# A change to a kernel

A Trainium2 kernel in Tile. Each change is traced through the code before it is run; then its result is given, and at the end why.

## The inputs

From the reference program:

~~~python
D_MODEL = 1024
BATCH = 1
SEQ = 256
DEPTH = 2
DEC_BATCH = 1
DEC_SEQ = 256
PAST_LEN = 128
HY_WIDTH = D_MODEL // 2
HY_ORDER = 2
FILT_EMB = 33
FILT_BANDS = (FILT_EMB - 1) // 2
FILT_HIDDEN = 64
DECAY_TARGET = 1e-2
FAST_DECAY_PCT = 0.3
SLOW_DECAY_PCT = 1.5
N_DIR = 2
HEAD_DIM = 64
N_Q_HEADS = (D_MODEL // 2) // HEAD_DIM
N_KV_HEADS = 2
GQA_GROUP = N_Q_HEADS // N_KV_HEADS
WINDOW = 128
BLOCK = 128
ROPE_THETA = 10000.0
ATTN_WIDTH = N_Q_HEADS * HEAD_DIM
KV_WIDTH = N_KV_HEADS * HEAD_DIM
HY_COLS = (HY_ORDER + 1) * HY_WIDTH
IN_COLS = HY_COLS + ATTN_WIDTH + 2 * KV_WIDTH + 2 * D_MODEL
SPLITS = (HY_COLS, HY_COLS + ATTN_WIDTH, HY_COLS + ATTN_WIDTH + KV_WIDTH,
          HY_COLS + ATTN_WIDTH + 2 * KV_WIDTH, HY_COLS + ATTN_WIDTH + 2 * KV_WIDTH + D_MODEL)
PEER_HEADS = 8
N_KEYS = 128
N_EXPERTS = N_KEYS * N_KEYS
PEER_TOPK = 16
PEER_QDIM = 256
PEER_HALF = PEER_QDIM // 2
PEER_CHUNK = 128
EPS = 1e-6
kernel_name = "hybrid_hyena_swa_peer_encoder"
~~~

The reference program's inputs, by name, type and shape:

~~~text
x_prompt: float32 [1, 256, 1024]
x_sample: float32 [1, 256, 1024]
c_prompt: float32 [1, 1024]
c_sample: float32 [1, 1024]
w_mod: float32 [2, 1024, 6144]
b_mod: float32 [2, 6144]
g_norm1: float32 [2, 1024]
g_norm2: float32 [2, 1024]
w_in: float32 [2, 1024, 4352]
conv_w: float32 [2, 3, 1536]
conv_b: float32 [2, 1536]
f_w1: float32 [2, 33, 64]
f_b1: float32 [2, 64]
f_freq: float32 [2, 64]
f_w2: float32 [2, 64, 64]
f_b2: float32 [2, 64]
f_w3: float32 [2, 64, 2048]
f_bias: float32 [2, 2, 512]
q_gain: float32 [2, 64]
k_gain: float32 [2, 64]
sink: float32 [2, 8]
w_pa: float32 [2, 512, 1024]
w_pb: float32 [2, 512, 1024]
w_out: float32 [2, 1024, 1024]
peer_wq: float32 [2, 1024, 2048]
peer_k1: float32 [2, 128, 128]
peer_k2: float32 [2, 128, 128]
peer_u: float32 [2, 16384, 1024]
peer_v: float32 [2, 16384, 1024]
~~~

## The kernel

This version passes the check below. Parts that the changes do not touch are left out, as marked.

~~~python
import math
from contextlib import ExitStack
import numpy as np
import concourse.bass as bass
import concourse.tile as tile
from concourse import mybir
from concourse._compat import with_exitstack
import concourse._compat as _compat
def _warn_once_fixed(msg, *args, **kwargs):
    pass
_compat.warn_once_per_call_stack = _warn_once_fixed
_compat.log.warn_once_per_call_stack = _warn_once_fixed
# ... lines 13 to 15 left out
RIGHT = 'right'
F16 = mybir.dt.float16
U32 = mybir.dt.uint32
AF = mybir.ActivationFunctionType
OP = mybir.AluOpType
# ... lines 21 to 23 left out
L = 2
T = 512
TS = 256
NT = 4
TD = 384
ND = TD // 16
VG = 8
# ... lines 31 to 37 stand in the diff
HYW = 512
NH = 8
TOPK = 16
# ... lines 41 to 50 left out
(C_BMOD, C_G1, C_G2, C_CW, C_CB, C_FB, C_QG, C_KG, C_FB1, C_FF, C_FB2, C_SINK, N_COLS) = (
    0, 48, 56, 64, 100, 112, 120, 121, 122, 123, 124, 125, 133)
@with_exitstack
def trunk(ctx, tc, xT, cT, c_rows, w_mod0, w_modT, cols, w_in, f_w1, f_w2, f_w3, w_pab, w_out, w_q, k12, u_tab, v_tab, u_rows,
          c_mat, c_zt, c_dec, c_dft, c_idft, c_rope, c_mask, yT):
    nc = tc.nc
    E = ctx.enter_context
    pers = E(tc.tile_pool(name="pers", bufs=1))
    wp = E(tc.tile_pool(name="wp", bufs=2))
# ... lines 60 to 70 stand in the diff
        gates_ = [[(w_in, l, 19 + 2 * i, N_IN), (w_in, l, 20 + 2 * i, N_IN)] for i in range(KD)]
        for i in range(4):
            order += gates_[i]
        for i in range(KD):
            order += [(w_pab, l, i, KD)] + (gates_[i + 4] if i + 4 < KD else [])
# ... lines 76 to 82 stand in the diff
    def load_next():
        src, l, i, n = order[st["load"]]
        r = wp.tile([128, 1024], F32, name="wraw", bufs=LOADS + 1)
        raw[st["load"]] = r
# ... lines 87 to 90 left out
        src, l, i, n = order[j]
# ... lines 92 to 98 left out
    def weight(src, l, i):
        j = st["use"]
        assert order[j][0].tensor.name == src.tensor.name and order[j][1:3] == (l, i), (order[j], i)
        while st["prep"] < min(len(order), j + PREPS + 1):
            prep_next()
        st["use"] += 1
        return ready.pop(j)
    def mm3(out, a, b, first, last):
        nc.tensor.matmul(out, lhsT=a[0], rhs=b[1], start=first, stop=False)
        nc.tensor.matmul(out, lhsT=a[0], rhs=b[0], start=False, stop=False)
        nc.tensor.matmul(out, lhsT=a[1], rhs=b[0], start=False, stop=last)
    def mm3_chunk(out, w, rhs, k0=0, k1=KD, n=T):
        for k in range(k0, k1):
            mm3(out, (w[0][:, k * 128:(k + 1) * 128], w[1][:, k * 128:(k + 1) * 128]),
                (rhs[0][:, k - k0, :n], rhs[1][:, k - k0, :n]), k == k0, k == k1 - 1)
# ... lines 114 to 116 left out
        nc.vector.tensor_scalar(m, src, scale, EPS, op0=OP.mult, op1=OP.add)
# ... lines 118 to 124 left out
    def run_all(gen):
        for _ in gen:
            pass
    def pull(gen, budget):
        while gen is not None and budget > 0:
            c = next(gen, None)
            if c is None:
                return None
# ... lines 133 to 152 stand in the diff
    gain = [pers.tile([128, 2, KD, 2], F32, name=f"gain{l}") for l in range(L)]
# ... lines 154 to 201 stand in the diff
        k = pool.tile([64, TS], F32, name="sk")
        nc.vector.tensor_scalar(k, a, INV2PI, MAGIC, op0=OP.mult, op1=OP.add)
        nc.vector.tensor_scalar(k, k, -MAGIC, None, op0=OP.add)
        for c in (PI2_A, PI2_B, PI2_C):
# ... lines 206 to 264 stand in the diff
                nc.vector.tensor_copy(ssum[:, t:t + 1], pt[t][:, 0:1])
            r = np_.tile([128, NT], F32, name="r")
            rsqrt(np_, r, ssum, 1.0 / D, "r")
            rb = bank([128, T], "rb")
            for t in range(NT):
# ... lines 270 to 300 stand in the diff
                return p
            def conv(i):
                p = proj(7 + i).rearrange("p (s t) -> p s t", s=2)
                o = hy[:, i, :].rearrange("p (s t) -> p s t", s=2)
                cw = [col[l][:, C_CW + 12 * j + i:C_CW + 12 * j + i + 1] for j in range(3)]
                nc.scalar.activation(o, p, AF.Identity, bias=col[l][:, C_CB + i:C_CB + i + 1], scale=cw[1])
                nc.vector.scalar_tensor_tensor(o[:, :, 1:], p[:, :, :TS - 1], cw[0], o[:, :, 1:],
# ... lines 308 to 324 stand in the diff
                for j in range(2):
                    p = proj(19 + 2 * i + j)
# ... lines 327 to 340 stand in the diff
                for i in range(4):
                    split(yaH[:, i, :], yaL[:, i, :], hy[:, i, :])
                for i in range(KD):
                    w = weight(w_pab, l, i)
                    sg = sgs.pop(i)
                    for j, y in ((1, (ybH, ybL)), (0, (yaH, yaL))):
                        p = bank([128, T], "pab")
                        mm3_chunk(p, w, y, 4 * j, 4 * j + 4)
                        nc.vector.tensor_mul(sg[j], sg[j], p)
# ... lines 350 to 364 stand in the diff
            if a < b:
                nc.vector.scalar_tensor_tensor(x[:, i, a:b], p[:, a - t0:b - t0], modc[l][:, at + i, s:s + 1],
                                               x[:, i, a:b], op0=OP.mult, op1=OP.add)
    def attention(l, ap, proj, yb):
# ... lines 369 to 375 left out
        pss = bank([128, NT, 6, 2], "qss")
        for n, i in enumerate((4, 5, 0, 1, 2, 3)):
            p = proj(n)
            sq = ap.tile([128, T], F32, name="qsq", bufs=2)
            nc.scalar.activation(sq, p, AF.Square)
# ... lines 381 to 387 stand in the diff
        nc.scalar.copy(vT, p)
        r = ap.tile([128, NT, 6, 2], F32, name="rq")
        rsqrt(ap, r, pss, 1.0 / 64, "rq")
# ... lines 391 to 402 left out
            rs = ap.tile([128, 2, TS], F32, name="rs", bufs=2)
# ... lines 404 to 432 left out
            es = ap.tile([128, NH], F32, name="es", bufs=2)
# ... lines 434 to 458 left out
                pt = ap.tile([128, 2, 2, 128], F32, name="pt", bufs=2)
# ... lines 460 to 467 left out
        for t in range(NT):
            if t + 1 < NT:
                S[t + 1] = soft(t + 1)
# ... lines 471 to 482 stand in the diff
                for c in range(4):
                    nc.tensor.transpose(p[:, c, :], hy[:, c, s * TS + t * 128:s * TS + (t + 1) * 128], ident)
                nc.scalar.copy(u[:, t, :], p.rearrange("p c n -> p (c n)"))
# ... lines 486 to 503 left out
        def inverse(o, s, Y):
            tc_ = slice(s * TS, (s + 1) * TS)
            for c in range(0, 4, 2):
# ... lines 507 to 513 left out
                for i in range(2):
                    fb = col[l][:, C_FB + 4 * o + c + i:C_FB + 4 * o + c + i + 1]
                    nc.vector.scalar_tensor_tensor(cy[:, i, :], hy[:, c + i, tc_], fb, p[:, i, :],
# ... lines 517 to 525 stand in the diff
            Y = []
            for s in range(2):
                Y.append(next(g[s]))
# ... lines 529 to 532 left out
    def top16(src, scr, v, ix):
        nc.vector.max(out=v[:, 0:8], in_=src)
        nc.vector.match_replace(out=scr, in_to_replace=v[:, 0:8], in_values=src, imm_value=NEG_TOP)
# ... lines 536 to 543 stand in the diff
                p = bank([128, NT, 128], "sc")
                for t in range(NT):
                    nc.tensor.matmul(p[:, t, :], lhsT=q[:, t * 128:(t + 1) * 128], rhs=kk[:, j, :],
                                     start=True, stop=True)
                s = qp.tile([128, NT, 128], F32, name="sc", bufs=3)
                nc.scalar.copy(s, p)
                for t in range(NT):
                    scr = qp.tile([128, 128], F32, name="scr", bufs=2)
                    top16(s[:, t, :], scr, val[:, t, j, h, :], ixu[:, t, j, h, :])
            last = None
            for h in range(NH):
                for j in range(2):
                    p = bank([128, T], "q")
                    mm3_chunk(p, weight(w_q, l, 2 * h + j), (hH, hL))
                    q = qp.tile([128, T], F32, name="qT", bufs=2)
                    nc.scalar.copy(q, p)
# ... lines 560 to 565 stand in the diff
        HB = 4
        shp = [128, HB, TOPK, TOPK]
        io16 = iota[:, None, None, 0:TOPK].to_broadcast(shp)
# ... lines 569 to 573 left out
        for at, i0, i1, n in CAND:
# ... lines 575 to 606 left out
                oh = rp.tile(shp, F32, name="oh")
# ... lines 608 to 619 left out
    def route_tiles(l, rp, rb, val, ixu, tiles):
        for t in range(TD // 128):
            while len(tiles) > 1:
                yield 1.0
            eg = rp.tile([128, 3, NH, TOPK], F32, name="eg", bufs=1)
            yield from route(rp, val, ixu, t, eg)
            p = bank([128, 3, 128], "egT")
# ... lines 627 to 651 stand in the diff
            nc.scalar.activation(stg[b][:, :, g * 4:g * 4 + 4].rearrange("p e t -> p t e"), p, AF.Copy,
                                 scale=1.0 / GSCALE)
            if g == 3:
                nc.scalar.dma_start(g_d[l][t * 8 + b], stg.pop(b))
# ... lines 656 to 683 stand in the diff
    def gathered(l, gp, rp, val, ixu, hrow, yrow):
        eg = gp.tile([128, 3, NH, TOPK], F32, name="egl")
        yield from route(rp, val, ixu, NT - 1, eg)
# ... lines 687 to 691 left out
        a = gp.tile([128, 128], F32, name="ga")
        rows = {}
        seq = [(tab, j) for tab in (u_rows, v_rows) for j in range(128)]
        AHEAD = 3
        def fetch(i):
            tab, j = seq[i]
            r = gp.tile([128, D], F32, name="row", bufs=AHEAD + 1)
            nc.gpsimd.indirect_dma_start(out=r[:, :], out_offset=None, in_=tab[:, :],
                                         in_offset=bass.IndirectOffsetOnAxis(ap=idx[:, j:j + 1], axis=0))
            rows[i] = r
        for i in range(AHEAD):
            fetch(i)
        for i, (tab, j) in enumerate(seq):
# ... lines 705 to 712 left out
                    nc.vector.tensor_mul(a[:, c], a[:, c], ef[:, 2, c])
            elif j == 0:
                nc.vector.tensor_scalar(yrow, r, a[:, 0:1], None, op0=OP.mult)
# ... lines 716 to 821 stand in the diff
        nc.sync.dma_start(yT[:, k:k + 2, :], x[:, k:k + 2, :])
def _constants():
    f32 = np.float32
    p = np.arange(128)
    ident = np.eye(128)
    rot = np.zeros((128, 128))
    for m in range(128):
        if m % 64 < 32:
            rot[m + 32, m] = -1.0
        else:
# ... lines 832 to 838 stand in the diff
    ang = (bands * w).astype(f32).astype(np.float64)
    zt = np.zeros((64, TS), f32)
# ... lines 841 to 849 stand in the diff
    dft = np.concatenate([np.cos(th), np.sin(th)], axis=1)
    dft = dft.reshape(2, 128, 512).transpose(1, 0, 2).astype(f32)
    wf = np.where(k == 0, 1.0, 2.0)[:, None] / n
    idft = np.concatenate([np.cos(th) * wf, np.sin(th) * wf], axis=0)
    idft = idft.reshape(4, 128, TS).transpose(1, 0, 2).astype(f32)
    inv = (10000.0 ** (-np.arange(0, 64, 2) / 64.0)).astype(f32)
    ra = (np.arange(TS, dtype=f32)[:, None] * inv[None, :]).astype(f32).astype(np.float64)
# ... lines 857 to 859 left out
    return dict(c_mat=mats, c_zt=zt, c_dec=dec, c_dft=dft, c_idft=idft, c_rope=rope, c_mask=mask)
def _chunks(w):
    l, k, n = w.shape
    return w.reshape(l, k // 128, 128, n // 128, 128).transpose(0, 3, 2, 1, 4).reshape(l, n // 128, 128, k)
def _arrays(a):
    a = {k: np.asarray(v) for k, v in a.items()}
    out = {}
    x = np.concatenate([a["x_prompt"][0], a["x_sample"][0]], axis=0)
    out["xT"] = x.T.reshape(KD, 128, T).transpose(1, 0, 2)
# ... lines 869 to 875 stand in the diff
        w = w.reshape(L, -1, 128)
        cols[:, :, at:at + w.shape[1]] = w.transpose(0, 2, 1)
    put(C_BMOD, a["b_mod"])
# ... lines 879 to 885 left out
    for at, n in ((C_FB1, "f_b1"), (C_FF, "f_freq"), (C_FB2, "f_b2")):
# ... lines 887 to 890 left out
    hy, q, k, v, ga, gb = np.split(w, [1536, 2048, 2176, 2304, 3328], axis=2)
# ... lines 892 to 923 left out
~~~

## The check

Each version is built for the chip and then run in the instruction-level simulator with its race detector on. The run must end, and the outputs must be finite and agree with the reference within bounds. A version can fail by a data race, a semaphore race, a deadlock, NaN or inf, wrong values, a read of memory that it has not written, or a refusal by the build. The simulator fills memory that was never written with NaN and refuses most reads of bytes that still belong to an earlier tile. Tile gives a tile its slot at its first write; tiles of one tag take their slots in the order in which the code first writes them, while other ready work may be reordered; a deadlock over slots is found when the kernel is built.

## Change 1, to the kernel above

~~~diff
--- before.py
+++ after.py
@@ -31,7 +31,9 @@
 NC = 64
 CAND = ((0, 0, 1, 16), (16, 1, 4, 8), (40, 4, 8, 4), (56, 8, 16, 1))
 GSCALE = 32768.0
-GU = 160
+GU = 128
+R0 = 104
+GEND = 101
 GT_RATE = 2.0
 D = 1024
 KD = 8
@@ -60,11 +62,14 @@
     ps = E(tc.tile_pool(name="ps", bufs=8, space=PSUM))
     dp = E(tc.tile_pool(name="dp", bufs=1, space=DRAM))
     v_rows = v_tab.rearrange("l c p n -> (l c p) n")
+    def pool(**kw):
+        return tc.tile_pool(reuse_waits="tile", **kw)
     def bank(shape, name="b"):
         return ps.tile(shape, F32, name=name, tag="b")
     def split(h, lo, src):
         nc.scalar.copy(h, src)
         return nc.vector.tensor_sub(lo, src, h.bitcast(F32))
+    V_ORDER = list(range(R0, 128)) + list(range(R0))
     order = []
     for l in range(L):
         order += [(w_in, l, i, N_IN) for i in range(19)]
@@ -76,7 +81,7 @@
         order += [(w_out, l, i, KD) for i in range(KD)]
         order += [(w_q, l, i, 16) for i in range(16)]
         order += [(u_tab, l, i, 128) for i in range(128)]
-        order += [(v_tab, l, i, 128) for i in range(128)]
+        order += [(v_tab, l, i, 128) for i in V_ORDER]
     st = dict(load=0, prep=0, use=0)
     raw, ready = {}, {}
     LOADS, PREPS = 3, 2
@@ -133,20 +138,12 @@
             budget -= c
         return gen
     x = pers.tile([128, KD, T], F32, name="x")
-    col = []
-    for l in range(L):
-        t = pers.tile([128, N_COLS], F32, name=f"col{l}")
-        nc.sync.dma_start(t, cols[l])
-        col.append(t)
-    for k in range(0, KD, 2):
-        nc.sync.dma_start(x[:, k:k + 2, :], xT[:, k:k + 2, :])
-    mats = pers.tile([128, 5, 128], F32, name="mats")
-    nc.sync.dma_start(mats, c_mat)
-    ident, rotm, blk, iota, ones = (mats[:, i, :] for i in range(5))
+    col = [pers.tile([128, N_COLS], F32, name=f"col{l}") for l in range(L)]
+    mats = pers.tile([128, 388], F32, name="mats")
+    nc.sync.dma_start(col[0], cols[0])
+    ident, rotm, iota = (mats[:, i * 128:(i + 1) * 128] for i in range(3))
+    halves, ones = mats[:, 384:386], mats[:, 386:388]
     iota2 = pers.tile([128, 128, 2], F16, name="iota2")
-    nc.vector.tensor_copy(iota2, iota[:, :, None].to_broadcast([128, 128, 2]))
-    iota16 = pers.tile([128, 128], F16, name="iota16")
-    nc.vector.tensor_copy(iota16, iota)
     hH = pers.tile([128, KD, T], F32R, name="hH")
     hL = pers.tile([128, KD, T], F32R, name="hL")
     modc = [pers.tile([128, 48, 2], F32, name=f"modc{l}") for l in range(L)]
@@ -154,48 +151,38 @@
     flt_d = [[dp.tile([128, 4, HYW], F32, name=f"flt_d{l}{o}") for o in range(2)] for l in range(L)]
     a_d = [dp.tile([128 // VG, 128, VG, TD], F32, name=f"a_d{l}") for l in range(L)]
     g_d = [dp.tile([ND, 128, 128, 16], F32, name=f"g_d{l}") for l in range(L)]
-    def mod_finish(l, part, src):
-        lo, hi = ((0, 16), (16, 48))[part]
-        nc.vector.tensor_add(modc[l][:, lo:hi, :], src,
-                             col[l][:, C_BMOD + lo:C_BMOD + hi, None].to_broadcast([128, hi - lo, 2]))
-        sc0, g0 = ((8, C_G1), (32, C_G2))[part]
-        nc.vector.scalar_tensor_tensor(gain[l][:, part], modc[l][:, sc0:sc0 + 8, :], 1.0,
-                                       col[l][:, g0:g0 + 8, None].to_broadcast([128, 8, 2]),
-                                       op0=OP.add, op1=OP.mult)
-    def modulation_first():
-        with tc.tile_pool(name="m0", bufs=1) as mp:
-            ct = mp.tile([128, KD, 2], F32, name="ct")
-            nc.sync.dma_start(ct, cT)
-            sct = mp.tile([128, KD, 2], F32, name="sct")
-            nc.scalar.activation(sct, ct, AF.Silu)
-            p = bank([128, 16, 2], "mod")
-            for j in list(range(8, 16)) + list(range(8)):
-                w = mp.tile([128, 1024], F32, name="mraw", bufs=8)
-                nc.sync.dma_start(w, w_mod0[j])
-                for k in range(KD):
-                    nc.tensor.matmul(p[:, j, :], lhsT=w[:, k * 128:(k + 1) * 128], rhs=sct[:, k, :],
-                                     start=k == 0, stop=k == KD - 1)
-            mod_finish(0, 0, p)
-    def modulation(l, part, mp, cb):
-        lo, hi = ((0, 16), (16, 48))[part]
-        acc = mp.tile([128, hi - lo, 2], F32, name=f"macc{part}")
+    def mod_finish(l, lo, hi):
+        m = modc[l][:, lo:hi, :]
+        nc.vector.tensor_add(m, m, col[l][:, C_BMOD + lo:C_BMOD + hi, None].to_broadcast([128, hi - lo, 2]))
+        for part, (sc0, g0) in enumerate(((8, C_G1), (32, C_G2))):
+            if lo <= sc0 < hi:
+                nc.vector.scalar_tensor_tensor(gain[l][:, part], modc[l][:, sc0:sc0 + 8, :], 1.0,
+                                               col[l][:, g0:g0 + 8, None].to_broadcast([128, 8, 2]),
+                                               op0=OP.add, op1=OP.mult)
+    def modulation(todo, mp, cb, bufs):
         ws = {}
-        def fetch(j):
-            if j < hi:
-                w = mp.tile([128, 1024], F32, name="mraw", bufs=3)
-                nc.sync.dma_start(w, w_modT[l, j])
-                ws[j] = w
-        fetch(lo)
-        fetch(lo + 1)
-        for j in range(lo, hi):
-            fetch(j + 2)
-            w = ws.pop(j)
+        def fetch(n):
+            if n < len(todo):
+                w = mp.tile([128, 1024], F32, name="mraw", bufs=bufs)
+                nc.sync.dma_start(w, w_modT[todo[n][0], todo[n][1]])
+                ws[n] = w
+        for n in range(bufs - 1):
+            fetch(n)
+        for n, (l, j) in enumerate(todo):
+            fetch(n + bufs - 1)
+            w = ws.pop(n)
             for s in range(2):
                 junk = mp.tile([128, 1024], BF16, name="junk")
                 nc.vector.scalar_tensor_tensor(junk, w, 1.0, cb[:, s, :], op0=OP.mult, op1=OP.mult,
-                                               accum_out=acc[:, j - lo, s:s + 1])
+                                               accum_out=modc[l][:, j, s:s + 1])
+            if j % 8 == 7:
+                mod_finish(l, j - 7, j + 1)
             yield 1
-        mod_finish(l, part, acc)
+    def load_cb(pool):
+        cb = pool.tile([128, 2, D], F32, name="cb")
+        nc.sync.dma_start(cb, c_rows[None].to_broadcast([128, 2, D]))
+        nc.scalar.activation(cb, cb, AF.Silu)
+        return cb
     def sine(pool, out, p, b, f):
         a = pool.tile([64, TS], F32, name="sa")
         nc.vector.tensor_scalar(a, p, b, f, op0=OP.add, op1=OP.mult)
@@ -206,59 +193,68 @@
             nc.vector.scalar_tensor_tensor(a, k, -c, a, op0=OP.mult, op1=OP.add)
         nc.vector.tensor_scalar(a, a, PI_LO, -PI_LO, op0=OP.min, op1=OP.max)
         nc.scalar.activation(out, a, AF.Sin)
-    def filters(l):
-        with tc.tile_pool(name=f"flt{l}", bufs=1) as fp:
-            zt = fp.tile([64, TS], F32, name="zt")
-            nc.sync.dma_start(zt, c_zt)
-            w12 = fp.tile([64, 2, 64], F32, name="w12")
-            nc.sync.dma_start(w12[:, 0, :], f_w1[l])
-            nc.sync.dma_start(w12[:, 1, :], f_w2[l])
-            w3 = fp.tile([64, 4, HYW], F32, name="w3")
-            nc.sync.dma_start(w3, f_w3[l].rearrange("k (j n) -> k j n", j=4))
-            dec = fp.tile([128, 2, 2, HYW], F32, name="dec")
-            nc.sync.dma_start(dec, c_dec)
-            dft = fp.tile([128, 2, 512], F32, name="dftf")
-            nc.sync.dma_start(dft, c_dft)
-            p = bank([64, TS], "fmlp")
-            nc.tensor.matmul(p, lhsT=w12[:, 0, :], rhs=zt, start=True, stop=True)
-            a1 = fp.tile([64, TS], F32, name="a1")
-            sine(fp, a1, p, col[l][0:64, C_FB1:C_FB1 + 1], col[l][0:64, C_FF:C_FF + 1])
-            p = bank([64, TS], "fmlp2")
-            nc.tensor.matmul(p, lhsT=w12[:, 1, :], rhs=a1, start=True, stop=True)
-            a2 = fp.tile([64, TS], F32, name="a2")
-            sine(fp, a2, p, col[l][0:64, C_FB2:C_FB2 + 1], col[l][0:64, C_FF:C_FF + 1])
-            if True:
-                for o in range(2):
-                    e = fp.tile([128, 2, 2, HYW], F32, name="e", bufs=2)
+    def filter_inputs(l, fp):
+        t = dict(zt=fp.tile([64, TS], F32, name="zt"), w12=fp.tile([64, 2, 64], F32, name="w12"),
+                 w3=fp.tile([64, 4, HYW], F32, name="w3"), dec=fp.tile([128, 2, HYW], F32, name="dec"),
+                 dft=fp.tile([128, 2, 512], F32, name="dftf"))
+        nc.sync.dma_start(t["zt"], c_zt)
+        nc.sync.dma_start(t["w12"][:, 0, :], f_w1[l])
+        nc.sync.dma_start(t["w12"][:, 1, :], f_w2[l])
+        nc.sync.dma_start(t["w3"], f_w3[l].rearrange("k (j n) -> k j n", j=4))
+        nc.sync.dma_start(t["dec"], c_dec)
+        nc.sync.dma_start(t["dft"], c_dft)
+        return t
+    def filters(l, fp, t):
+        w12, w3, dec, dft = t["w12"], t["w3"], t["dec"], t["dft"]
+        p = bank([64, TS], "fmlp")
+        nc.tensor.matmul(p, lhsT=w12[:, 0, :], rhs=t["zt"], start=True, stop=True)
+        a1 = fp.tile([64, TS], F32, name="a1")
+        sine(fp, a1, p, col[l][0:64, C_FB1:C_FB1 + 1], col[l][0:64, C_FF:C_FF + 1])
+        yield 1
+        p = bank([64, TS], "fmlp2")
+        nc.tensor.matmul(p, lhsT=w12[:, 1, :], rhs=a1, start=True, stop=True)
+        a2 = fp.tile([64, TS], F32, name="a2")
+        sine(fp, a2, p, col[l][0:64, C_FB2:C_FB2 + 1], col[l][0:64, C_FF:C_FF + 1])
+        yield 1
+        es = []
+        for o in range(2):
+            e = fp.tile([128, 2, 2, HYW], F32, name="e", bufs=2)
+            for t in range(2):
+                hd = []
+                for d in range(2):
+                    p = bank([128, HYW], "fh")
+                    nc.tensor.matmul(p, lhsT=a2[:, t * 128:(t + 1) * 128], rhs=w3[:, 2 * o + d, :],
+                                     start=True, stop=True)
+                    h = fp.tile([128, HYW], F32, name=f"h{d}")
+                    nc.vector.tensor_mul(h, p, dec[:, t, :])
+                    if d == 1 and t == 0:
+                        nc.vector.memset(h[0:1, :], 0.0)
+                    hd.append(h)
+                for s, op in enumerate((OP.add, OP.subtract)):
+                    nc.vector.tensor_tensor(e[:, t, s, :], hd[0], hd[1], op=op)
+                yield 1
+            es.append(e)
+        yield "dft"
+        for o, e in enumerate(es):
+            for s in range(2):
+                fs = fp.tile([128, 2, HYW], F32, name="fst", bufs=2)
+                for f in range(2):
+                    p = bank([128, HYW], "fd")
+                    c0 = s * 256 + f * 128
                     for t in range(2):
-                        hd = []
-                        for d in range(2):
-                            p = bank([128, HYW], "fh")
-                            nc.tensor.matmul(p, lhsT=a2[:, t * 128:(t + 1) * 128], rhs=w3[:, 2 * o + d, :],
-                                             start=True, stop=True)
-                            h = fp.tile([128, HYW], F32, name=f"h{d}", bufs=2)
-                            nc.vector.tensor_mul(h, p, dec[:, d, t, :])
-                            hd.append(h)
-                        for s, op in enumerate((OP.add, OP.subtract)):
-                            nc.vector.tensor_tensor(e[:, t, s, :], hd[0], hd[1], op=op)
-                    fs = fp.tile([128, 4, HYW], F32, name="fst", bufs=2)
-                    for s in range(2):
-                        for f in range(2):
-                            p = bank([128, HYW], "fd")
-                            c0 = s * 256 + f * 128
-                            for t in range(2):
-                                nc.tensor.matmul(p, lhsT=dft[:, t, c0:c0 + 128], rhs=e[:, t, s, :],
-                                                 start=t == 0, stop=t == 1)
-                            nc.scalar.copy(fs[:, s * 2 + f, :], p)
-                    nc.sync.dma_start(flt_d[l][o], fs)
-    def norm(l, part, rows=None):
-        with tc.tile_pool(name=f"nm{l}{part}", bufs=1) as np_:
+                        nc.tensor.matmul(p, lhsT=dft[:, t, c0:c0 + 128], rhs=e[:, t, s, :],
+                                         start=t == 0, stop=t == 1)
+                    nc.scalar.copy(fs[:, f, :], p)
+                    yield 1
+                nc.scalar.dma_start(flt_d[l][o][:, 2 * s:2 * s + 2, :], fs)
+    def norm(l, part, hq=None, filler=None):
+        with pool(name=f"nm{l}{part}", bufs=1) as np_:
             pt = [bank([128, 2], "ss") for _ in range(NT)]
             for k in range(KD):
                 sq = np_.tile([128, T], F32, name="sq", bufs=3)
                 nc.scalar.activation(sq, x[:, k, :], AF.Square)
                 for t in range(NT):
-                    nc.tensor.matmul(pt[t], lhsT=sq[:, t * 128:(t + 1) * 128], rhs=ones[:, 0:2],
+                    nc.tensor.matmul(pt[t], lhsT=sq[:, t * 128:(t + 1) * 128], rhs=ones,
                                      start=k == 0, stop=k == KD - 1)
             ssum = np_.tile([128, NT], F32, name="ssum")
             for t in range(NT):
@@ -270,31 +266,38 @@
                 nc.tensor.transpose(rb[:, t * 128:(t + 1) * 128], r[:, t:t + 1].to_broadcast([128, 128]), ident)
             sh = (0, 24)[part]
             for k in range(KD):
-                t1 = np_.tile([128, T], F32, name="t1", bufs=2)
-                nc.vector.tensor_mul(t1, x[:, k, :], rb)
-                hf = np_.tile([128, T], F32, name="hf", bufs=3)
-                for s in range(2):
-                    c = slice(s * TS, (s + 1) * TS)
-                    B, A = modc[l][:, sh + k, s:s + 1], gain[l][:, part, k, s:s + 1]
-                    if s:
-                        nc.scalar.activation(hf[:, c], t1[:, c], AF.Identity, bias=B, scale=A)
-                    else:
-                        nc.vector.tensor_scalar(hf[:, c], t1[:, c], A, B, op0=OP.mult, op1=OP.add)
-                split(hH[:, k, :], hL[:, k, :], hf)
-                if rows is not None:
-                    if k % 4 == 0:
-                        p = bank([128, 4, 128], "hn")
-                    nc.tensor.transpose(p[:, k % 4, :], hf[:, TD:], ident)
-                    if k % 4 == 3:
-                        nc.scalar.copy(rows[:, (k - 3) * 128:(k + 1) * 128], p.rearrange("p a b -> p (a b)"))
-    def mixer(l):
+                t1 = np_.tile([128, T], F32, name="t1", bufs=3)
+                half = [(slice(s * TS, (s + 1) * TS), modc[l][:, sh + k, s:s + 1], gain[l][:, part, k, s:s + 1])
+                        for s in range(2)]
+                for c, B, A in half:
+                    nc.vector.scalar_tensor_tensor(t1[:, c], x[:, k, c], A, rb[:, c], op0=OP.mult, op1=OP.mult)
+                for c, B, A in half:
+                    nc.scalar.activation(hH[:, k, c], t1[:, c], AF.Identity, bias=B)
+                if hq is not None:
+                    nc.scalar.activation(hq[:, k, :], t1[:, TD:], AF.Identity, bias=half[1][1])
+                for c, B, A in half:
+                    nc.vector.scalar_tensor_tensor(hL[:, k, c], t1[:, c], B, hH[:, k, c].bitcast(F32),
+                                                   op0=OP.add, op1=OP.subtract)
+                filler = pull(filler, 2)
+            run_all(filler or [])
+    def row_copy(hrow, hq):
+        for q in range(2):
+            p = bank([128, 4, 128], "hn")
+            for k in range(4):
+                nc.tensor.transpose(p[:, k, :], hq[:, 4 * q + k, :], ident)
+            nc.scalar.copy(hrow[:, q * 512:(q + 1) * 512], p.rearrange("p a b -> p (a b)"))
+    def mixer(l, fx):
         with ExitStack() as mx:
-            yp = mx.enter_context(tc.tile_pool(name=f"yp{l}", bufs=1))
+            yp = mx.enter_context(pool(name=f"yp{l}", bufs=1))
             hy = yp.tile([128, 12, T], F32, name="hy")
             yb = yp.tile([128, 4, T], F32, name="yb")
-            cb = yp.tile([128, 2, D], F32, name="cb")
-            nc.sync.dma_start(cb, c_rows[None].to_broadcast([128, 2, D]))
-            nc.scalar.activation(cb, cb, AF.Silu)
+            cb = load_cb(yp)
+            dft = yp.tile([128, 2, 512], F32, name="dft")
+            nc.sync.dma_start(dft, c_dft)
+            idft = yp.tile([128, 4, TS], F32, name="idft")
+            nc.sync.dma_start(idft, c_idft)
+            F = yp.tile([128, 4, HYW], F32, name="F")
+            md = modulation([(l, j) for j in range(16, 48)] + [(l + 1, j) for j in range(16) if l + 1 < L], yp, cb, 2)
             def proj(i):
                 p = bank([128, T], "zin")
                 mm3_chunk(p, weight(w_in, l, i), (hH, hL))
@@ -308,17 +311,17 @@
                                                op0=OP.mult, op1=OP.add)
                 nc.vector.scalar_tensor_tensor(o[:, :, :TS - 1], p[:, :, 1:], cw[2], o[:, :, :TS - 1],
                                                op0=OP.mult, op1=OP.add)
-            with tc.tile_pool(name=f"at{l}", bufs=1) as ap:
-                md = modulation(l, 1, ap, cb)
+            with pool(name=f"at{l}", bufs=1) as ap:
                 at = attention(l, ap, proj, yb)
                 next(at)
                 for i in range(12):
                     conv(i)
                     at = pull(at, 1)
-                    md = pull(md, 3 if i >= 4 else 2)
-                run_all(md or [])
+                    md = pull(md, 1)
+                nc.sync.dma_start(F, flt_d[l][0])
                 run_all(at or [])
-            sp = mx.enter_context(tc.tile_pool(name=f"sp{l}", bufs=4))
+            sx = ExitStack()
+            sp = sx.enter_context(pool(name=f"sp{l}", bufs=4))
             sgs = {}
             def gate(i):
                 sgs[i] = []
@@ -327,14 +330,14 @@
                     s = sp.tile([128, T], F32, name=f"sg{j}")
                     nc.scalar.activation(s, p, AF.Sigmoid)
                     sgs[i].append(s)
-            with tc.tile_pool(name=f"hp{l}", bufs=1) as hp:
-                for n, _ in enumerate(hyena(l, hp, hy)):
+            with pool(name=f"hp{l}", bufs=1) as hp:
+                for n, _ in enumerate(hyena(l, hp, hy, dft, idft, F)):
                     if n in (2, 5, 8):
                         gate(n // 3)
-            with tc.tile_pool(name=f"mg{l}", bufs=1) as mp:
-                md = modulation(l + 1, 0, mp, cb) if l + 1 < L else None
+                    md = pull(md, 1)
+            m = hy[:, 4:12, :]
+            with sx, pool(name=f"mg{l}", bufs=1) as mp:
                 yaH, yaL, ybH, ybL = (mp.tile([128, 4, T], F32R, name=f"y{i}") for i in range(4))
-                m = hy[:, 4:12, :]
                 gate(3)
                 for i in range(4):
                     split(ybH[:, i, :], ybL[:, i, :], yb[:, i, :])
@@ -350,15 +353,24 @@
                     nc.vector.tensor_add(m[:, i, :], sg[0], sg[1])
                     if i + 4 < KD:
                         gate(i + 4)
-                    md = pull(md, 1)
-                for i in range(KD):
-                    split(hH[:, i, :], hL[:, i, :], m[:, i, :])
-                for i in range(KD):
-                    p = bank([128, T], "out")
-                    mm3_chunk(p, weight(w_out, l, i), (hH, hL))
-                    residual(l, 16, i, p, 0, T)
                     md = pull(md, 2)
-                run_all(md or [])
+            fl = None
+            if l + 1 < L:
+                fp = fx.enter_context(pool(name=f"flt{l + 1}", bufs=1, side=RIGHT))
+                fl = filters(l + 1, fp, filter_inputs(l + 1, fp))
+            for i in range(KD):
+                split(hH[:, i, :], hL[:, i, :], m[:, i, :])
+            for i in range(KD):
+                p = bank([128, T], "out")
+                mm3_chunk(p, weight(w_out, l, i), (hH, hL))
+                residual(l, 16, i, p, 0, T)
+                md = pull(md, 2)
+                if fl is not None and i < 6:
+                    next(fl)
+            run_all(md or [])
+            if fl is not None:
+                assert next(fl) == "dft"
+            return fl
     def residual(l, at, i, p, t0, t1):
         for s in range(2):
             a, b = max(t0, s * TS), min(t1, (s + 1) * TS)
@@ -381,7 +393,7 @@
             g = C_QG if i < 4 else C_KG
             nc.vector.tensor_scalar(qk[:, i, :], p, col[l][:, g:g + 1], None, op0=OP.mult)
             for t in range(NT):
-                nc.tensor.matmul(pss[:, t, i, :], lhsT=sq[:, t * 128:(t + 1) * 128], rhs=blk[:, 0:128:64],
+                nc.tensor.matmul(pss[:, t, i, :], lhsT=sq[:, t * 128:(t + 1) * 128], rhs=halves,
                                  start=True, stop=True)
         p = proj(6)
         vT = ap.tile([128, T], F32, name="vT")
@@ -471,12 +483,8 @@
                 yield 1
             values(t, S.pop(t))
             yield 1
-    def hyena(l, hp, hy):
-        dft = hp.tile([128, 2, 512], F32, name="dft")
-        nc.sync.dma_start(dft, c_dft)
-        idft = hp.tile([128, 4, TS], F32, name="idft")
-        nc.sync.dma_start(idft, c_idft)
-        def spectrum(o, s, F):
+    def hyena(l, hp, hy, dft, idft, F):
+        def spectrum(o, s):
             u = hp.tile([128, 2, HYW], F32, name="u", bufs=2)
             for t in range(2):
                 p = bank([128, 4, 128], "ut")
@@ -517,9 +525,9 @@
                                                    op0=OP.mult, op1=OP.add)
                 nc.vector.tensor_mul(hy[:, c:c + 2, tc_], cy, hy[:, 4 + 4 * o + c:6 + 4 * o + c, tc_])
         for o in range(2):
-            F = hp.tile([128, 4, HYW], F32, name="F")
-            nc.sync.dma_start(F, flt_d[l][o])
-            g = [spectrum(o, s, F) for s in range(2)]
+            if o:
+                nc.sync.dma_start(F, flt_d[l][o])
+            g = [spectrum(o, s) for s in range(2)]
             for s in range(2):
                 next(g[s])
                 yield 1
@@ -536,8 +544,8 @@
         nc.vector.max(out=v[:, 8:16], in_=scr)
         nc.vector.max_index(out=ix[:, 0:8], in_max=v[:, 0:8], in_values=src)
         nc.vector.max_index(out=ix[:, 8:16], in_max=v[:, 8:16], in_values=scr)
-    def queries(l, val, ixu):
-        with tc.tile_pool(name=f"qp{l}", bufs=1) as qp:
+    def queries(l, val, ixu, hrow, hq):
+        with pool(name=f"qp{l}", bufs=1) as qp:
             kk = qp.tile([128, 2, 128], F32, name="kk")
             nc.sync.dma_start(kk, k12[l])
             def scores(q, h, j):
@@ -560,6 +568,8 @@
                     if last is not None:
                         scores(*last)
                     last = (q, h, j)
+                    if (h, j) == (0, 1):
+                        row_copy(hrow, hq)
             scores(*last)
     ROUTED = 1000.0
     def route(rp, val, ixu, t, eg):
@@ -627,25 +637,25 @@
             for j in range(3):
                 nc.tensor.transpose(p[:, j, :], eg[:, j].rearrange("p a b -> p (a b)"), ident)
             E16 = rb.tile([128, 2, 128], F16, name="E16", bufs=2)
-            gs = rb.tile([128, 5, 128], F32, name="gs", bufs=2)
-            g16 = rp.tile([128, 2, 128], F16, name="g16", bufs=1)
+            gs = rb.tile([128, 3, 128], F32, name="gs", bufs=2)
+            g16 = rb.tile([128, 2, 128], F16, name="g16", bufs=2)
             nc.vector.tensor_copy(E16, p[:, 0:2])
-            nc.vector.tensor_copy(gs[:, 3], p[:, 0])
             nc.vector.tensor_scalar(gs[:, 2], p[:, 2], GSCALE, None, op0=OP.mult)
             nc.vector.tensor_copy(g16[:, 0], gs[:, 2])
             nc.vector.tensor_copy(gs[:, 0], g16[:, 0])
             nc.vector.tensor_sub(g16[:, 1], gs[:, 2], gs[:, 0])
             nc.vector.tensor_copy(gs[:, 1], g16[:, 1])
-            tiles.append((t, E16, gs))
+            tiles.append((t, E16, gs, g16))
             yield 1.2
     def gates(l, rp, tiles):
         stg = {}
         late = []
-        def finish(t, b, g, oh, o1):
+        def finish(t, b, g, oh, o1, o1v):
             p = bank([128, 4, 128], "G")
             for k in range(4):
                 for n in range(2):
-                    nc.tensor.matmul(p[:, k, :], lhsT=oh[:, 1, k // 2, :, k % 2], rhs=o1[:, k, n, :],
+                    nc.tensor.matmul(p[:, k, :], lhsT=oh[:, 1, k // 2, :, k % 2],
+                                     rhs=o1[:, k, n, :] if k < 2 else o1v[:, n, :, k % 2],
                                      start=n == 0, stop=n == 1)
             if g == 0:
                 stg[b] = rp.tile([128, 128, 16], F32, name="stg", bufs=2)
@@ -656,28 +666,26 @@
         for tt in range(TD // 128):
             while not tiles:
                 yield 1
-            t, E16, gs = tiles[0]
+            t, E16, gs, g16 = tiles[0]
             for b in range(8):
                 for g in range(4):
                     t0 = b * 16 + g * 4
                     oh = rp.tile([128, 2, 2, 128, 2], F16, name="o12", bufs=3)
-                    o1 = rp.tile([128, 4, 2, 128], F16, name="o1", bufs=2)
+                    o1 = rp.tile([128, 2, 2, 128], F16, name="o1", bufs=2)
+                    o1v = rp.tile([128, 2, 128, 2], F16, name="o1v", bufs=2)
                     for j in range(2):
                         src = E16[:, j, t0:t0 + 4].rearrange("p (g t) -> p g t", t=2)
                         nc.vector.tensor_tensor(oh[:, j], src[:, :, None, :].to_broadcast([128, 2, 128, 2]),
                                                 iota2[:, None].to_broadcast([128, 2, 128, 2]), op=OP.is_equal)
-                    for k in range(4):
+                    for k in range(2):
                         for n in range(2):
-                            c = slice(t0 + k, t0 + k + 1)
-                            if k == 3:
-                                nc.vector.tensor_scalar(o1[:, k, n, :], iota16, gs[:, 3, c], gs[:, n, c],
-                                                        op0=OP.is_equal, op1=OP.mult)
-                            else:
-                                nc.scalar.activation(o1[:, k, n, :], oh[:, 0, k // 2, :, k % 2], AF.Copy,
-                                                     scale=gs[:, n, c])
+                            nc.scalar.activation(o1[:, k, n, :], oh[:, 0, 0, :, k], AF.Copy,
+                                                 scale=gs[:, n, t0 + k:t0 + k + 1])
+                    nc.vector.tensor_tensor(o1v, oh[:, 0, 1, None].to_broadcast([128, 2, 128, 2]),
+                                            g16[:, :, None, t0 + 2:t0 + 4].to_broadcast([128, 2, 128, 2]), op=OP.mult)
                     if late:
                         finish(*late.pop(0))
-                    late.append((t, b, g, oh, o1))
+                    late.append((t, b, g, oh, o1, o1v))
                     yield 1
             finish(*late.pop(0))
             tiles.pop(0)
@@ -716,106 +724,159 @@
             else:
                 nc.vector.scalar_tensor_tensor(yrow, r, a[:, j:j + 1], yrow, op0=OP.mult, op1=OP.add)
             yield 1.15
-    def peer(l, hrow):
+    def peer(l, hrow, hq):
         with ExitStack() as px:
-            gp = px.enter_context(tc.tile_pool(name=f"gp{l}", bufs=1))
+            gp = px.enter_context(pool(name=f"gp{l}", bufs=1))
             yrow = gp.tile([128, D], F32, name="yrow")
             ra = ExitStack()
-            rp = ra.enter_context(tc.tile_pool(name=f"ra{l}", bufs=1, side=RIGHT))
+            rp = ra.enter_context(pool(name=f"ra{l}", bufs=1, side=RIGHT))
             val = rp.tile([128, NT, 2, NH, TOPK], F32, name="val")
             ixu = rp.tile([128, NT, 2, NH, TOPK], U32, name="ixu")
-            queries(l, val, ixu)
+            queries(l, val, ixu, hrow, hq)
             vx = ExitStack()
             vp = None
-            with tc.tile_pool(name=f"rt{l}", bufs=1) as rb:
-                ga = gathered(l, gp, rp, val, ixu, hrow, yrow)
-                tiles = []
-                rt = route_tiles(l, rp, rb, val, ixu, tiles)
-                gt = gates(l, rb, tiles)
-                done = 0
-                for c in range(128):
+            gx = ExitStack()
+            rb = gx.enter_context(pool(name=f"rt{l}", bufs=1))
+            ga = gathered(l, gp, rp, val, ixu, hrow, yrow)
+            tiles = []
+            rt = route_tiles(l, rp, rb, val, ixu, tiles)
+            gt = gates(l, rb, tiles)
+            res = {}
+            ablk, gblk = {}, {}
+            def fetch(c):
+                if c % 4 == 0 and c < R0:
+                    a4 = vp.tile([128, 4, TD], F32, name="va4", bufs=2)
+                    nc.sync.dma_start(a4, a_d[l][c // VG, :, c % VG:c % VG + 4, :])
+                    ablk[c // 4] = a4
+                if c % VG == 0:
+                    g4 = vp.tile([128, ND, VG, 16], F32, name="vg4", bufs=2)
+                    nc.sync.dma_start(g4, g_d[l][:, :, c:c + VG, :].rearrange("b p c t -> p b c t"))
+                    gblk[c // VG] = g4
+            def prep(n):
+                if n + 4 < 128:
+                    fetch(V_ORDER[n + 4])
+                c = V_ORDER[n]
+                a4, g4 = res[c // 4] if c >= R0 else ablk[c // 4], gblk[c // VG]
+                wf = vp.tile([128, TD], F32, name="wf", bufs=2)
+                nc.vector.tensor_mul(wf.rearrange("p (b t) -> p b t", t=16),
+                                     a4[:, c % 4, :].rearrange("p (b t) -> p b t", t=16), g4[:, :, c % VG, :])
+                sH = vp.tile([128, TD], F32R, name="sH", bufs=3)
+                sL = vp.tile([128, TD], F32R, name="sL", bufs=3)
+                split(sH, sL, wf)
+                return sH, sL
+            done = 0
+            gq = 0
+            for c in range(128):
+                p = bank([128, TD], "a")
+                mm3_chunk(p, weight(u_tab, l, c), (hH, hL), n=TD)
+                if c < R0:
                     if c % 2 == 0:
                         a2 = rb.tile([128, 2, TD], F32, name="a2", bufs=2)
-                    p = bank([128, TD], "a")
-                    mm3_chunk(p, weight(u_tab, l, c), (hH, hL), n=TD)
                     nc.scalar.activation(a2[:, c % 2, :], p, AF.Gelu)
                     if c % 2:
                         nc.scalar.dma_start(a_d[l][c // VG, :, c % VG - 1:c % VG + 1, :], a2)
-                    if done == 0:
-                        b = 2.6
-                        while b > 0 and not done:
-                            e = next(ga)
-                            b -= e
-                            if e == ROUTED:
-                                done, c0 = 1, c
-                    else:
-                        rt = pull(rt, 0.7 if tiles else 2.6)
-                        gt = pull(gt, 1)
-                        with tc.issue_after(st["last"]):
-                            while done - 1 < GU * (c - c0) / (127 - c0):
-                                next(ga)
-                                done += 1
-                    if rt is None and vp is None:
-                        ra.close()
-                        vp = vx.enter_context(tc.tile_pool(name=f"vp{l}", bufs=1, side=RIGHT))
-                assert rt is None and gt is None
+                else:
+                    if c % 4 == 0:
+                        res[c // 4] = rs.tile([128, 4, TD], F32, name=f"res{c // 4}")
+                    nc.scalar.activation(res[c // 4][:, c % 4, :], p, AF.Gelu)
+                if done == 0:
+                    b = 2.6
+                    while b > 0 and not done:
+                        e = next(ga)
+                        b -= e
+                        if e == ROUTED:
+                            done, c0 = 1, c
+                else:
+                    rt = pull(rt, 0.7 if tiles else 2.6)
+                    if tiles or gq:
+                        if gq == 0:
+                            c1 = c
+                            gq = 1
+                        while gt is not None and gq - 1 < 100 * (c + 1 - c1) / (GEND - c1):
+                            gt = pull(gt, 1)
+                            gq += 1
+                    with tc.issue_after(st["last"]):
+                        while done - 1 < GU * (c - c0) / (127 - c0):
+                            next(ga)
+                            done += 1
+                if rt is None and vp is None:
+                    ra.close()
+                    vp = vx.enter_context(pool(name=f"vp{l}", bufs=1, side=RIGHT))
+                if c == R0 - 1:
+                    assert rt is None and gt is None
+                    gx.close()
+                    rs = px.enter_context(pool(name=f"rs{l}", bufs=1))
+                if c == 116:
+                    for n in range(4):
+                        fetch(V_ORDER[n])
             with vx:
                 y = [bank([128, TD], f"y{d}") for d in range(KD)]
-                ablk, gblk = {}, {}
-                def fetch(c):
-                    if c % 4 == 0 and c < 128:
-                        a4 = vp.tile([128, 4, TD], F32, name="va4", bufs=2)
-                        nc.sync.dma_start(a4, a_d[l][c // VG, :, c % VG:c % VG + 4, :])
-                        ablk[c // 4] = a4
-                    if c % VG == 0 and c < 128:
-                        g4 = vp.tile([128, ND, VG, 16], F32, name="vg4", bufs=2)
-                        nc.sync.dma_start(g4, g_d[l][:, :, c:c + VG, :].rearrange("b p c t -> p b c t"))
-                        gblk[c // VG] = g4
-                def prep(c):
-                    fetch(c + 4)
-                    a4, g4 = ablk[c // 4], gblk[c // VG]
-                    wf = vp.tile([128, TD], F32, name="wf", bufs=2)
-                    nc.vector.tensor_mul(wf.rearrange("p (b t) -> p b t", t=16),
-                                         a4[:, c % 4, :].rearrange("p (b t) -> p b t", t=16), g4[:, :, c % VG, :])
-                    sH = vp.tile([128, TD], F32R, name="sH", bufs=3)
-                    sL = vp.tile([128, TD], F32R, name="sL", bufs=3)
-                    split(sH, sL, wf)
-                    return sH, sL
-                for c in range(4):
-                    fetch(c)
                 ready_s = [prep(0)]
-                for c in range(128):
-                    w = weight(v_tab, l, c)
-                    if c + 1 < 128:
-                        ready_s.append(prep(c + 1))
+                for n in range(128):
+                    w = weight(v_tab, l, V_ORDER[n])
+                    if n + 1 < 128:
+                        ready_s.append(prep(n + 1))
                     s = ready_s.pop(0)
                     for d in range(KD):
                         ds_ = slice(d * 128, (d + 1) * 128)
-                        mm3(y[d], (w[0][:, ds_], w[1][:, ds_]), s, c == 0, c == 127)
+                        mm3(y[d], (w[0][:, ds_], w[1][:, ds_]), s, n == 0, n == 127)
                     with tc.issue_after(st["last"]):
-                        while done - 1 < min(256, GU + (256 - GU) * (c + 1) / 126):
+                        while done - 1 < min(256, GU + (256 - GU) * (n + 1) / 124):
                             next(ga)
                             done += 1
                 run_all(ga)
-                for d in range(KD):
-                    residual(l, 40, d, y[d], 0, TD)
                 for q in range(2):
+                    for d in range(4 * q, 4 * q + 4):
+                        residual(l, 40, d, y[d], 0, TD)
                     p = bank([128, 4, 128], "yt")
                     for d in range(4):
                         nc.tensor.transpose(p[:, d, :], yrow[:, (4 * q + d) * 128:(4 * q + d + 1) * 128], ident)
                     for d in range(4):
                         residual(l, 40, 4 * q + d, p[:, d, :], TD, T)
-    modulation_first()
-    norm(0, 0)
-    filters(0)
+    with pool(name="f0", bufs=1) as fp:
+        mx = ExitStack()
+        mp = mx.enter_context(pool(name="m0", bufs=1))
+        ct = mp.tile([128, KD, 2], F32, name="ct")
+        nc.sync.dma_start(ct, cT)
+        fin = filter_inputs(0, fp)
+        cb = load_cb(mp)
+        sct = mp.tile([128, KD, 2], F32, name="sct")
+        nc.scalar.activation(sct, ct, AF.Silu)
+        md = modulation([(0, j) for j in range(8, 16)], mp, cb, 3)
+        wsh = []
+        for j in range(8):
+            w = mp.tile([128, 1024], F32, name=f"wsh{j}")
+            nc.sync.dma_start(w, w_mod0[j])
+            wsh.append(w)
+            if j == 0:
+                nc.sync.dma_start(mats, c_mat)
+            if j % 2:
+                nc.sync.dma_start(x[:, j - 1:j + 1, :], xT[:, j - 1:j + 1, :])
+        nc.sync.dma_start(col[1], cols[1])
+        fl = filters(0, fp, fin)
+        p = bank([128, 8, 2], "mod")
+        for j in range(8):
+            fl = pull(fl, 1) if j < 6 else fl
+            md = pull(md, 1)
+            for k in range(KD):
+                nc.tensor.matmul(p[:, j, :], lhsT=wsh[j][:, k * 128:(k + 1) * 128], rhs=sct[:, k, :],
+                                 start=k == 0, stop=k == KD - 1)
+        nc.vector.tensor_copy(modc[0][:, 0:8, :], p)
+        mod_finish(0, 0, 8)
+        run_all(md or [])
+        assert next(fl) == "dft"
+        mx.close()
+        nc.vector.tensor_copy(iota2, iota[:, :, None].to_broadcast([128, 128, 2]))
+        norm(0, 0, filler=fl)
+    fx = ExitStack()
     for l in range(L):
-        mixer(l)
-        with tc.tile_pool(name=f"hr{l}", bufs=1) as hrp:
+        fl = mixer(l, fx)
+        with pool(name=f"hr{l}", bufs=1) as hrp, fx:
             hrow = hrp.tile([128, D], F32, name="hrow")
-            norm(l, 1, hrow)
-            if l + 1 < L:
-                filters(l + 1)
-            peer(l, hrow)
+            hq = hrp.tile([128, KD, 128], F32, name="hq")
+            norm(l, 1, hq, filler=fl)
+            fx.close()
+            peer(l, hrow, hq)
         if l + 1 < L:
             norm(l + 1, 0)
     for k in range(0, KD, 2):
@@ -832,7 +893,7 @@
             rot[m - 32, m] = 1.0
     blk = (p[:, None] // 64 == p[None, :] // 64).astype(float)
     iota = np.broadcast_to(p[None, :].astype(float), (128, 128))
-    mats = np.stack([ident, rot, blk, iota, np.ones((128, 128))], axis=1).astype(f32)
+    mats = np.concatenate([ident, rot, iota, blk[:, 0:128:64], np.ones((128, 2))], axis=1).astype(f32)
     t = np.arange(TS, dtype=f32) / f32(TS - 1)
     w = (f32(2.0 * math.pi) * np.arange(TS, dtype=f32)[:, None] / f32(TS)).astype(f32)
     bands = np.linspace(1e-4, 15, 16, dtype=f32)[None, :]
@@ -841,9 +902,7 @@
     zt[:33] = np.concatenate([t[:, None], np.cos(ang), -np.sin(ang)], axis=1).T
     deltas = np.linspace(math.log(1e-2) / 1.5, math.log(1e-2) / 0.3, HYW, dtype=f32)
     dec = np.exp((-t[:, None] * np.abs(deltas)).astype(f32).astype(np.float64))
-    dec1 = dec.copy()
-    dec1[0] = 0.0
-    dec = np.stack([dec, dec1]).reshape(2, 2, 128, HYW).transpose(2, 0, 1, 3).astype(f32)
+    dec = dec.reshape(2, 128, HYW).transpose(1, 0, 2).astype(f32)
     n = 2 * TS - 1
     k = np.arange(TS)
     th = 2.0 * math.pi * ((k[:, None] * k[None, :]) % n) / n
@@ -869,7 +928,7 @@
     c = np.concatenate([a["c_prompt"], a["c_sample"]], axis=0)
     out["cT"] = c.T.reshape(KD, 128, 2).transpose(1, 0, 2)
     out["c_rows"] = c
-    out["w_mod0"] = _chunks(a["w_mod"][:, :, :2 * D])[0]
+    out["w_mod0"] = _chunks(a["w_mod"][:, :, :D])[0]
     out["w_modT"] = a["w_mod"].transpose(0, 2, 1).reshape(L, 48, 128, D)
     cols = np.zeros((L, 128, N_COLS), np.float32)
     def put(at, w):
~~~

### Trace

1. Hunks in order.
- Constants: `GU` 160→128, new `R0 = 104`, `GEND = 101`.
- `pool` helper with `reuse_waits="tile"`; `V_ORDER`; the v_tab load order.
- `mats` becomes [128,388]; `blk`, `iota16` go; `halves`, `ones` are two columns each.
- `modulation` accumulates straight into `modc`; `mod_finish` takes lo, hi.
- `filters` becomes a generator; decay loses its d axis.
- `norm` fuses gain, writes `hq`, pulls a filler; `row_copy` is new.
- `mixer`: `dft`, `idft`, `F`, `mraw` move to `yp`; filters of l+1 run on the right side.
- `hyena` loses its `dft` and `idft` loads; `gates` gets `o1v`; `peer` keeps chunks 104..127 in `res`.
- Start-up, main loop and host arrays follow.

2. Constants matrix. The host concatenates 128+128+128+2+2 = 388 columns. The slices are ident 0:128, rot 128:256, iota 256:384, halves 384:386, ones 386:388. `blk[:, 0:128:64]` is the old strided operand precomputed. `iota2` is written after `mats` lands. Any other use of `blk` or `iota16` would sit in left-out lines; every printed use is replaced.

3. Does every `modc` byte get written before its read? At start, j = 8..15 go through DVE with `accum_out=modc[l][:, j, s:s+1]`. At j = 15 `mod_finish(0, 8, 16)` runs, where `lo <= sc0 < hi` holds for 8, giving gain part 0. Columns 0..7 come from PE: `tensor_copy(modc[0][:, 0:8, :], p)`, then bias with `mod_finish(0, 0, 8)`, no gain. `w_mod0` is cut to D columns, so 8 chunks, matching `range(8)`.
In the mixer todo is 16..47, then 0..15 of l+1. Finishes fall at 23, 31, 39 (gain part 1, C_G2), 47, 7, 15. `residual(l, 16, ...)` reads 16..23, needing 8 pulls; the 12 convs supply more. `run_all(md or [])` closes the rest before `norm(l, 1)`.
Slots: bufs=2, `fetch(0)`; at n=1 `fetch(2)` reuses w0's slot, whose reads are already emitted. With bufs=3 the first two fetches precede and n=1 fetches 3 over w0.

4. Filter generator yields: two after the sines, four in the o,t loops, then "dft": the seventh. Start-up pulls six (`j < 6`) and then asserts "dft"; the mixer calls `next(fl)` for i = 0..5 and then asserts. Both match. The remaining eight yields go through `pull(filler, 2)`, all numeric. Does the loop variable `t` clobber the dict? `t["zt"]` is read before the first `for t`, and the others were unpacked. Both `e` tiles live across "dft" in bufs=2. The old dec1 zeroed row 0 of the second direction; `memset(h[0:1, :], 0.0)` at d=1, t=0 does so before the add and subtract. `flt_d` halves 0:2 and 2:4 cover all four rows.

5. `norm`: t1 = x·A·rb, one PSUM operand in the DVE op. hH = t1+B by ACT, hL = (t1+B)−hH. `hq` takes t1[:, 384:512] with `half[1][1]`, which is B of s=1; those columns lie in 256..511. `row_copy` transposes hq[:, 4q+k] into hrow columns q·512+k·128, emitted at (h,j) = (0,1), before `gathered` reads hrow.

6. `F` in `yp`: loaded for o=0 after the convs, reloaded under `if o:` after the o=0 spectra are emitted, so the tracked write-after-read holds. `flt_d[1]` is written in norm(0,1), ahead of mixer(1).

7. `o1v`. In0 is oh[:,0,1,None], [128,1,128,2] broadcast over n. In1 is g16[:, :, None, t0+2:t0+4], [128,2,1,2] broadcast over experts. Output [n, e, kk] is one-hot times the half-precision part n for token t0+2+kk. `finish` reads `o1v[:, n, :, k % 2]` for k=2,3: kk=0,1, paired with oh group 1. Correct, and products with 0/1 are exact. Ring: bufs=2 with one late entry, so iteration n writes the slot of n−2, already finished. `g16` bufs=2 with at most two queued tiles: tile 2 replaces tile 0 after its pop.

8. Residency. c=104 is divisible by 4, so res[26] is allocated after `rs` opens at the end of c=103. The last a_d pair is c=102,103. `fetch` reads a_d only for c<104: at c=100 block 12, columns 4:8, all written.
First trip: c=116 fetches 104..107: only gblk[13]. prep(0) uses res[26][:,0] and gblk[13]. Middle: prep(20) has c=124 and fetches V_ORDER[24]=0, both ablk[0] and gblk[0]; vg4 holds 15 and replaces 14, last used at 119. Last: n=127, c=103, ablk[25], gblk[12]. `weight(v_tab, l, V_ORDER[n])` matches the load order. g_d is complete, since gt is None at 103.

9. Does the assert at c=103 hold? Gates needs 96 steps plus one closing call. At c=100 the ratio reaches 1, giving 100 pulls, and a few more by 103. Waiting yields between tiles eat the slack; their number depends on route costs in left-out lines. The pacing targets three steps more than needed, so this remains a small risk.

10. Gather pacing: at c=127 done−1 = 128; in the v loop n=123 gives 256. PSUM: the eight `y` tiles hold all banks. yt for q=0 first writes after residuals 0..3 have freed four; no cycle.

11. Pools. `fp` on the right closes through `fx.close()` before `ra` opens there. mg then sp close by `with sx, pool(...)`. rb closes before rs on the left; vp opens after ra closes.

12. Space. pers printed: 49152+1552+1064+512+768+256 = 53304. wp, with three prepared pairs (lines left out, assumed): 16384+24576 = 40960. Together 94264.
- Mixer yp: 24576+8192+8192+4096+4096+8192+8192+2048 = 67584, to 161848. With sp 16384 and mg 32768: 211000. With fp instead, 50688: 212536.
- Peer: hr 8192, gp printed about 23040, rb 37888, vp 49152: about 212536.
- The Trainium skill's SBUF page gives about 208 KiB usable, 212992. These come just below, with left-out tiles uncounted. The exact total cannot be formed; a refusal for space is possible but not shown.

13. Weighing. No indexing, ordering or slot fault was found. Left open are the tight space and the pacing assert, both build refusals. The riskiest new access is prep's read of `res` and `gblk` in rotated order; `a4, g4 = res[c // 4] if c >= R0 else ablk[c // 4], gblk[c // VG]` together with the rotated fetch closes it. The forecast is a pass, with a space refusal as the main alternative.

Verdict before the run: it passes the check (chance of passing: 77 in 100).

### Result

The version passed the check.

## Why change 1 passed

A near version read memory that it had not written, or went out of bounds:

~~~text
RuntimeError: Attempt to read data for sbuf tensor col1_68 (id: 8) accessed memory that's uninitialized
~~~

From that version to this one:

~~~diff
--- before.py
+++ after.py
@@ -358,5 +358,4 @@
             if l + 1 < L:
                 fp = fx.enter_context(pool(name=f"flt{l + 1}", bufs=1, side=RIGHT))
-                nc.sync.dma_start(col[l + 1], cols[l + 1])
                 fl = filters(l + 1, fp, filter_inputs(l + 1, fp))
             for i in range(KD):
@@ -854,4 +853,5 @@
             if j % 2:
                 nc.sync.dma_start(x[:, j - 1:j + 1, :], xT[:, j - 1:j + 1, :])
+        nc.sync.dma_start(col[1], cols[1])
         fl = filters(0, fp, fin)
         p = bank([128, 8, 2], "mod")
~~~

The risky place is `col[1]`. The change replaces the loop that loaded both tiles with an allocation and `nc.sync.dma_start(col[0], cols[0])`, while layer l's mixer, which already held the modulation of layer l+1 columns 0 to 15, now chains it behind columns 16 to 47 of layer l and finishes it eight columns at a time, so that its first bias add comes earlier. There `mod_finish(1, 0, 8)` reads `col[l][:, C_BMOD + lo:C_BMOD + hi, None]` for l = 1. It runs inside the 40th step of `md`, after the 32 items 16..47 and then j = 0..7.

The line that keeps it right is `nc.sync.dma_start(col[1], cols[1])` at start-up, written before any mixer; Tile then orders the readers behind it.

The near version loaded `col[l + 1]` only after the merge loop. By then `md` has had 12 pulls beside the convs, 16 in the merge and one per hyena yield. Twelve hyena yields make 40; the printed code shows at least nine, with the rest left out. The message names `col1_68` as uninitialized but not the reader; likely it is that `mod_finish`. Tile's dependency tracking cannot order a read behind a write that the code writes later. The rule comes from the message and the check: memory never written must as a rule not be read.

On a chip. No chip run of this version is shown, and a pass in the simulator leaves that open.

The trace in hindsight. The decision rested on steps 3 to 11 finding no fault. The gap is in step 3: it lists the finishes at 7 and 15 of l+1 and asks only whether `modc` is written, never when `col[1]`, which the same line reads, is loaded. The line that the near version lacks at start-up was not named.

Step 12 guessed at the prepared-weight tiles and left tiles uncounted; step 9 rested on left-out route costs. The pass settles both doubts for the build: the space suffices and the assert at `R0 - 1` holds. Neither is a fault of the passing version.

To carry over. When a change moves work into an earlier phase and also splits up a load of its constants, count the generator steps to the first read of each constant tile and check that its load is written before that step.
